# A change to a kernel

A Trainium2 kernel in raw Bass. Each change is traced through the code before it is run; then its result is given, and at the end why.

## The inputs

From the reference program:

~~~python
D_MODEL = 1024
BATCH = 1
SEQ = 512
DEPTH = 1
EPS = 1e-6
HG_HEADS = 8
HG_DK = 128
HG_DV = D_MODEL // HG_HEADS
HG_KW = HG_HEADS * HG_DK
HG_VW = HG_HEADS * HG_DV
HG_CHUNK = 32
CONV_WIDTH = D_MODEL
CONV_K = 31
IN_SIZES = (HG_KW, HG_KW, HG_VW, HG_VW, CONV_WIDTH, CONV_WIDTH, D_MODEL, D_MODEL)
IN_SPLITS = tuple(int(s) for s in np.cumsum(IN_SIZES)[:-1])
N_IN = sum(IN_SIZES)
PEER_HEADS = 8
PEER_NKEYS = 128
PEER_EXPERTS = PEER_NKEYS * PEER_NKEYS
PEER_DQ = 256
PEER_TOPK = 16
PEER_BLOCK = 128
DEPTH_2 = 2
N_MIXERS = 3
HEAD_DIM = 64
BLOCK = 128
D_FF = 4 * D_MODEL
A_HEADS = D_MODEL // HEAD_DIM
A_GROUPS = ((128, 1, 6), (512, 4, 5), (2048, 16, 5))
B_HEADS = D_MODEL // (2 * HEAD_DIM)
C_HEADS = D_MODEL // HEAD_DIM
C_KV_HEADS = 4
C_GROUP = C_HEADS // C_KV_HEADS
GRID_W = 64
ROPE_THETA = 10000.0
AXIS_ROPE_DIM = HEAD_DIM // 2
NUM_BUCKETS = 32
REL_MAX_DISTANCE = 1024
REL_BIAS_HEADS = A_HEADS
_drawn_inputs = setup_inputs
def setup_inputs(seed=0):
    out = dict(first_inputs(seed))
    for name, value in second_inputs(seed + 1).items():
        if name != "x":
            out[name + "_2"] = value
    return out
def setup_inputs(seed=0):
    import zlib
    import numpy as np
    out = dict(_drawn_inputs(seed))
    spreads = {}
    factors = {'ada_b': 2.876,
     'norm1_g': 6.731,
     'hg_norm_g': 8.0,
     'conv_b': 7.927,
     'conv_ln_g': 8.0,
     'conv_ln_b': 8.0,
     'norm2_g': 6.133,
     'norm_mix_g_2': 4.848,
     'norm_final_g_2': 8.237,
     'b_lambda_2': 4.903,
     'b_subln_g_2': 46.441,
     'norm_mlp_g_2': 3.424}
    for name, (base, spread) in spreads.items():
        noise = np.random.default_rng([zlib.crc32(name.encode()), seed]).standard_normal(out[name].shape)
        drawn = base * np.exp(spread * noise) if base else spread * noise
        out[name] = jnp.asarray(drawn.astype(out[name].dtype))
    for name, factor in factors.items():
        out[name] = (out[name] * factor).astype(out[name].dtype)
    return out
~~~

## The kernel

This version passes the check below. Parts that the changes do not touch are left out, as marked.

~~~python
from contextlib import ExitStack, contextmanager
import numpy as np
import concourse.bass as bass
from concourse import mybir
from concourse.alu_op_type import AluOpType as ALU
P = 128
T = 512
D = 1024
KT = D // P
TT = T // P
EPS = 1e-6
HEADS = 8
CONV_K = 31
# ... lines 14 to 25 left out
RING = 4
BANKS = 4
Q_ADA1, Q_HEADS, Q_GATES, Q_WA, Q_WB, Q_WOUT, Q_WQ, Q_PEER = 0, 2, 6, 10, 11, 12, 13, 15
Q_QKV_A, Q_WO_A, Q_MLP_A = 47, 50, 51
Q_QKV_B, Q_WO_B, Q_MLP_B, Q_END = 59, 62, 63, 71
# ... lines 31 to 33 left out
for _name, _w in (("c", 8), ("ada_b", 48), ("norm1", 8), ("lb0", 8), ("lb1", 8), ("hgn", 8), ("conv_w", 8 * CONV_K),
# ... lines 35 to 39 left out
RS_NORM = (0, 10, 11, 12, 13, 14, 23, 24)
# ... lines 41 to 43 left out
class Steps:
# ... lines 45 to 65 left out
    def loop(self, n, per):
        at = self.count
        with self.eng.Fori(0, n) as i:
            self.regs.append((i, per))
            yield i
            self.regs.pop()
        assert self.count - at == per, (self.count - at, per)
        self.count = at + n * per
def build(nc, panels, xT, cols, consts, lmask, keysT, oh, rel, blam, ada_rest, outT, gdram, adram, btab, strips_dram):
# ... lines 75 to 78 left out
    v_, s_, g_, t_ = nc.vector, nc.scalar, nc.gpsimd, nc.tensor
    ctx = ExitStack()
    with ctx:
# ... lines 82 to 90 left out
        ps = ctx.enter_context(nc.psum_tensor("ps", [P, 8, 512], F32))
# ... lines 92 to 94 left out
        ring, ring_r = both("ring", [P, RING, KT, P])
        high_w = sb("high_w", [P, RING, KT, P], F32R)
        sq, sq_r = both("sq", [P, KT, T])
        st = sb("st", [P, 4, T])
        ms, sr, rt, rstd = (st[:, n, :] for n in range(4))
# ... lines 100 to 105 left out
        small = sb("small", [P, 96])
# ... lines 107 to 122 left out
        og, cv, sga, sgb = (view(4096 * n, KT, T) for n in range(4))
        og_r, cv_r, sga_r = parts[:3]
# ... lines 125 to 134 left out
        cvh = part_x
# ... lines 136 to 154 left out
        sg = view(16384, 2, T)
        glu = view(16384 + 1024, T + 32)
# ... lines 157 to 181 left out
        vtok = view(8192, TT, D)
# ... lines 183 to 199 left out
        w_slot = [sem(f"w_slot{i}") for i in range(RING)]
        hi_ready, lo_ready = sem("hi_ready"), sem("lo_ready")
        gemm_done = sem("gemm_done")
        bank_free = [sem(f"bank_free{i}") for i in range(BANKS)]
        x_in, c_in, in_ready = sem("x_in"), sem("c_in"), sem("in_ready")
        og_high, og_low = sem("og_high"), sem("og_low")
        cv_high = sem("cv_high")
        cols_in = sem("cols_in")
        dve_step, ones_set = sem("dve_step"), sem("ones_set")
        sq_ready, u_ready = sem("sq_ready"), sem("u_ready")
        stat_done, rs_ms, rs_sqrt = sem("stat_done"), sem("rs_ms"), sem("rs_sqrt")
# ... lines 211 to 252 left out
        def _(sp):
            for j in range(RING):
                sp.dma_start(ring[:, j], panels[j]).then_inc(w_slot[j], 16)
            with sp.Fori(0, 8 * Q_END // RING - 1) as i:
                for j in range(RING):
                    sp.wait_ge(gemm_done, i * RING + (j + 1))
                    sp.dma_start(ring[:, j], panels[i * RING + (RING + j)]).then_inc(w_slot[j], 16)
# ... lines 260 to 263 left out
        def _(pe):
            not_split = [8 * Q_HEADS]
            def start_panel(q8, j, split, unit=8):
                if unit == 4:
                    pe.wait_ge(lo_ready, q8 * 4 + (j + 1 - not_split[0]))
                    pe.wait_ge(bank_free[j], q8 * 1 + 0)
# ... lines 270 to 272 left out
                else:
                    pe.wait_ge(w_slot[j % RING], q8 * 32 + 16 * (j // RING + 1))
                if not (isinstance(q8, int) and q8 * 2 + j // BANKS == 0):
                    pe.wait_ge(bank_free[j % BANKS], q8 * 2 + j // BANKS)
            def panel(q8, j, x, n=T, unit=8, ready=None, ks=range(KT)):
# ... lines 278 to 281 left out
                for k in ks:
                    if ready:
                        pe.wait_ge(ready[0], ready[1] + k + 1)
                    if split:
                        wh, wl = (w[:, j % RING, k, :] for w in (high_w, ring_r))
                        xh, xl = (part[:, k, :] for part in x)
                        t_.matmul(out, wh, xh, start=(k == 0), stop=False)
                        t_.matmul(out, wh, xl, start=False, stop=False)
                        last = t_.matmul(out, wl, xh, start=False, stop=(k == KT - 1))
                    else:
                        last = t_.matmul(out, ring[:, j % RING, k, :], x[:, k, 0:n], start=(k == 0), stop=(k == KT - 1))
                if ks[-1] == KT - 1:
                    last.then_inc(gemm_done, 1)
# ... lines 295 to 300 stand in the diff
                last.then_inc(stat_done, 1)
            def normed(r):
                return u_ready, KT * (SPLIT_NORM[r] if r < 7 else 6)
# ... lines 304 to 309 stand in the diff
                        ins = t_.matmul(ps[:, 4 + n, :], ones[:], st[:, 1 + (2 * k + n) % 3, :], start=(k == 0), stop=(k == KT - 1))
                        ins.then_inc(stat_done if k == KT - 1 else sq_used, 1)
                    return
                pe.wait_ge(sq_ready, KT * (r + (r > 2) - (r > 3)) + k + 1)
                src = st[:, 1 + k % 3, :] if r in FOLDED else sq[:, k, :]
                ins = t_.matmul(ps[:, 4, :], ones[:], src, start=(k == 0), stop=(k == KT - 1))
                if k == KT - 1:
                    ins.then_inc(stat_done, 1)
                elif r in FOLDED:
# ... lines 319 to 325 left out
            pe.wait_ge(ones_set, 1)
# ... lines 327 to 377 left out
            def head_stat(h):
                pe.wait_ge(rs_ms, h * 1 + RS_HEAD)
                pe.wait_ge(osq_ready, h * 1 + 1)
                t_.matmul(ps[:, 4, :], ones[:], osq[:], start=True, stop=True).then_inc(stat_done, 1)
# ... lines 382 to 414 left out
            with pe.Fori(0, HEADS // 2 - 1) as i:
# ... lines 416 to 422 left out
            def conv_mean(k):
                pe.wait_ge(cv_ready, k + 1)
                ins = t_.matmul(ps[:, 6, :], ones[:], cv[:, k, :], start=(k == 0), stop=(k == KT - 1))
# ... lines 426 to 432 left out
            for j in range(KT):
                panel(Q_WA, j, (sq_r, og_r), ready=None if j else (og_low, 0))
# ... lines 435 to 440 left out
            for j in range(KT):
                panel(Q_WB, j, (cvh, cv_r), ready=None if j else (in_ready, 0))
# ... lines 443 to 446 left out
            for j in range(16):
                panel(Q_WQ + j // 8, j % 8, (uT_r, sq_r), ready=None if j else normed(1))
            for b in range(BANKS):
                pe.wait_ge(bank_free[b], 2 * (Q_WQ + 2))
# ... lines 451 to 459 left out
            for tt in range(TT):
                with pe.Fori(0, 3) as i:
                    for j in range(4):
                        panel(i + (2 * Q_PEER + PER_TILE * tt), j, (uT_r, sq_r), unit=4)
# ... lines 464 to 467 left out
                with pe.Fori(0, 4) as c:
                    for j in range(4):
# ... lines 470 to 477 left out
                        panel(c + (2 * Q_PEER + PER_TILE * tt + 3), j, (uT_r, sq_r), unit=4)
            with pe.Fori(0, 2 * GROUPS - PER_TILE * TT) as i:
                for j in range(4):
                    panel(i + (2 * Q_PEER + PER_TILE * TT), j, (uT_r, sq_r), unit=4)
            pe.wait_ge(g_evac, 130)
            def up(q, r=None):
                for j in range(8):
                    panel(q, j, (uT_r, sq_r), ready=normed(r) if r and j == 0 else None)
# ... lines 486 to 493 left out
            def hidden(s, q8, groups):
                up(q8, 4 if s == 1 else 6)
                with pe.Fori(0, groups // 2 - 1) as i:
# ... lines 497 to 506 left out
            with pe.Fori(0, GROUPS // 2 - 1) as i:
# ... lines 508 to 510 left out
            def attention(s, r, q_qkv, q_wo):
                a = att[s]
                for j in range(16):
                    panel(q_qkv + j // 8, j % 8, (uT_r, sq_r), ready=None if j else normed(r))
                    if j == 0:
                        norm(2 if s == 0 else 5)
                def token_major(j):
                    pe.wait_ge(bank_free[j % BANKS], 2 * (q_qkv + 2) + j // BANKS + 1)
# ... lines 519 to 523 left out
                for j in range(8):
                    panel(q_qkv + 2, j, (uT_r, sq_r))
# ... lines 526 to 529 left out
                for b in range(BANKS):
                    pe.wait_ge(bank_free[b], 2 * (q_qkv + 3))
# ... lines 532 to 561 left out
                def bstat(u):
                    pe.wait_ge(rs_ms, u + RS_B)
# ... lines 564 to 569 left out
                    last.then_inc(stat_done, 1)
# ... lines 571 to 580 left out
                if s == 0:
# ... lines 582 to 584 left out
                    with pe.Fori(0, 3) as i:
# ... lines 586 to 622 left out
        def _(act):
            act.dma_start(cc[:], cols).then_inc(cols_in, 16)
            act.dma_start(hT[:], xT).then_inc(x_in, 16)
            for dst, src in ((cst[:], consts), (ohs, oh), (rbs[:], rel), (lm, lmask), (lam, blam)):
                act.dma_start(dst, src).then_inc(c_in, 16)
            def taken(q8, j):
                act.wait_ge(gemm_done, q8 * 8 + (j + 1))
            def high(q8, j):
                if isinstance(q8, int) and 8 * q8 + j >= 8 * Q_END:
# ... lines 632 to 642 stand in the diff
                if r == 0:
                    if k == 0:
                        act.wait_ge(x_in, 16)
                else:
                    residual_done(r, k)
                if r == 2:
                    for n in range(2):
                        m = 2 * k + n
                        if m >= 3:
                            act.wait_ge(sq_used, m - 2)
                        s_.activation(st[:, 1 + m % 3, :], hT[:, k, :], ACT.Square, scale=col("final", k) if n else 1.0)\
# ... lines 654 to 659 left out
            def high_of(r, k):
                residual_done(2 if r == 3 else r, k)
                s_.activation(uT_r[:, k, :], hT[:, k, :], ACT.Copy, scale=small[:, 64 + k:65 + k] if r == 3 else col(GAIN[r], k))\
# ... lines 663 to 674 left out
            def norm(r):
                for k in range(0 if r == 0 else KT - 1, KT):
                    square(r, k)
                root(RS_NORM[r], r + (r >= 1))
                if r == 1:
                    high_x(r)
            def high_x(r):
# ... lines 682 to 684 left out
                for k in range(KT):
                    act.wait_ge(upre, n + k + 1)
                    if r < 2:
                        ins = s_.activation(uT_r[:, k, :], sq[:, k, :], ACT.Identity, bias=ada[:, 24 * r + k:24 * r + k + 1])
# ... lines 689 to 692 left out
            s_.activation(small[:, 0:8], cc[:, COLS["c"]:COLS["c"] + 8], ACT.Silu).then_inc(silu_c, 1)
            act.wait_ge(lb_sem, 1)
            s_.activation(lbt[:, 0:16], lbt[:, 0:16], ACT.Exp).then_inc(lb_sem, 1)
            act.wait_ge(ones_set, 1)
            norm(0)
            act.wait_ge(tab_done, 1)
            for n in range(4):
                s_.activation(gtab[:, n // 2, (n % 2) * 512:(n % 2) * 512 + 512], ps[0:16, n, :], ACT.Copy, scale=-1.0).then_inc(tab_sb, 1)
# ... lines 701 to 716 left out
            def head_log(t):
                act.wait_ge(rs_ms, t * 1 + (RS_HEAD + 1))
                s_.activation(sr[:], ms[:], ACT.Ln).then_inc(ms_log, 1)
            def head_root(t):
                act.wait_ge(ms_log, t * 1 + 1)
                s_.activation(rt[:], sr[:], ACT.Exp, scale=-0.5).then_inc(rs_sqrt, 1)
            def ada_load(h, n):
                if not (isinstance(h, int) and h * 4 + n < 2):
                    act.wait_ge(ada_used, h * 4 + (n - 1))
                at = ada_rest[4 * h + n:4 * h + n + 1] if isinstance(h, int) else ada_rest[bass.ds(h * 4 + n, 1)]
# ... lines 727 to 730 left out
            def head(h, hh, q8, ahead, before=True, last=False):
# ... lines 732 to 735 left out
                s_.activation(eb[:], ps[:, 0, :], ACT.Sigmoid).then_inc(bank_free[0], 1)
                taken(q8, j0 + 1)
                s_.activation(qb[:, hh, :], ps[:, 1, :], ACT.Copy).then_inc(bank_free[1], 1)
                taken(q8, j0 + 3)
                s_.activation(gb[:, hh, :], ps[:, 3, :], ACT.Silu).then_inc(bank_free[3], 1)
# ... lines 741 to 745 left out
                s_.activation(vb[:, hh], ps[:, 2, :].rearrange("p (a b) -> p a b", a=TT), ACT.Copy).then_inc(bank_free[2], 1)
                if before:
                    head_out(h + (-1))
                    head_log(h + (-1))
                act.wait_ge(b_ready, h * 1 + 1)
                s_.activation(eq[:, P:T], bb[:, P:T], ACT.Exp)
                for n in range(3):
                    s_.activation(ek[:, n * P:(n + 1) * P], bb[:, n * P:(n + 1) * P], ACT.Exp, scale=-1.0,
                                  bias=bb[:, n * P + P - 1:n * P + P])
                s_.activation(small[:, 40:42], bb[:, 2 * P - 1:3 * P:P], ACT.Exp).then_inc(ek_ready, 1)
                if before:
                    head_root(h + (-1))
# ... lines 758 to 778 left out
            def make_strips(c):
                act.dma_start(strips_dram[8 * c:8 * c + 8],
                              bass.AP(tensor=btab.tensor, offset=8 * 1024 * c + P - 1, ap=[[1024, 8], [-1, P], [1, STRIP]]))\
# ... lines 782 to 786 left out
            head(0, 0, Q_HEADS, 2, before=False)
            make_strips(0)
            with act.Fori(0, HEADS // 2 - 2) as i:
                head(i * 2 + 1, 1, i + Q_HEADS, 2)
                head(i * 2 + 2, 0, i + (Q_HEADS + 1), 2)
            head(5, 1, Q_HEADS + 2, 2)
            make_strips(1)
            head(6, 0, Q_HEADS + 3, 2)
            make_strips(2)
# ... lines 796 to 810 stand in the diff
                    act.wait_ge(og_ready, i * 2 + (par + 3))
                    if isinstance(i, int) and par == 0:
                        act.wait_ge(ada_done, 6)
                    s_.activation(sq_r[:, k, :], og[:, k, :], ACT.Copy).then_inc(og_high, 1)
                    taken(q8, j0 + 1)
                    if not (isinstance(i, int) and par == 0):
                        high(q8, j0 + 4)
                    for j, dst in ((2, sga), (3, sgb)):
                        taken(q8, j0 + j)
                        to = dst[:, 2 * i + par:2 * i + par + 1, :] if isinstance(i, int) else dst[:, bass.ds(i * 2 + par, 1), :]
                        s_.activation(to, ps[:, j:j + 1, :], ACT.Sigmoid).then_inc(bank_free[j], 1)
# ... lines 822 to 827 stand in the diff
                taken(Q_WA, j)
                high(Q_WA, j + 3)
            for k in range(KT):
                act.wait_ge(xc_ready, k + 1)
                s_.activation(uT[:, k, :], cv[:, k, :], ACT.Square).then_inc(lnsq_ready, 1)
            for j in range(4, 8):
                if j == 6:
                    root(RS_LN, 1)
                taken(Q_WA, j)
                high(Q_WA, j + 3)
            def conv_high(k):
                act.wait_ge(cvs_ready, k + 1)
                s_.activation(cvh[:, k, :], cv[:, k, :], ACT.Copy).then_inc(cv_high, 1)
            for k in range(KT):
                act.wait_ge(cvn_ready, k + 1)
                s_.activation(cv[:, k, :], cv[:, k, :], ACT.Silu, bias=col("ln_b", k)).then_inc(cvs_ready, 1)
# ... lines 844 to 852 left out
            for j in range(16):
                taken(Q_WQ, j)
                s_.activation(qpeer[:, j, :], ps[:, j % BANKS, :], ACT.Copy).then_inc(bank_free[j % BANKS], 1)
# ... lines 856 to 859 left out
            def early(b4, j):
                act.wait_ge(gemm_done, b4 * 4 + (8 * Q_PEER + j + 1))
                act.wait_ge(a_out, b4 * 64 + (16 * j + 16))
                s_.activation(act_out[:, 0, :], ps[:, j, :], ACT.Gelu).then_inc(bank_free[j], 1)
                k = (j + 3) % RING
                act.wait_ge(w_slot[k], b4 * 16 + (16 * (2 * Q_PEER + (j + 3) // RING) + 16))
                s_.activation(high_w[:, k], ring[:, k], ACT.Copy).then_inc(hi_ready, 1)
                act.wait_ge(bank_free[j], b4 * 1 + (2 * Q_PEER + 1))
                act.dma_start((adram[4 * b4 + j:4 * b4 + j + 1] if isinstance(b4, int) else adram[bass.ds(b4 * 4 + j, 1)]).rearrange("n p t -> p n t"), act_out[:])\
# ... lines 869 to 872 left out
            for tt in range(TT):
# ... lines 874 to 881 left out
                with act.Fori(0, 4) as c:
                    for j in range(4):
                        for par in range(2):
                            act.wait_ge(gmm_done, tt * 32 + c * 8 + (2 * j + par + 3))
                            s_.activation(gbuf[:, :, bass.ds(c * 32 + (8 * j + 4 * par), 4)].rearrange("p i t -> p t i"),
# ... lines 887 to 889 left out
            def gates(g, par):
                for k in range(8):
                    act.dma_start(gi[:, par, k, :].rearrange("p (a t) -> p a t", a=TT),
                                  gdram[:, bass.ds(g * 8 + k, 1)].rearrange("a i j t -> j (i a) t")).then_inc(g_in[par], 16)
            def fetch(m8, j, first=False):
                if not first:
                    act.wait_ge(hid_ready[0], m8 * 8 + (j - 3))
                act.dma_start(gel[:, j % 4:j % 4 + 1, :], adram[bass.ds(m8 * 8 + j, 1)].rearrange("n p t -> p n t")
                              if not isinstance(m8, int) else adram[8 * m8 + j:8 * m8 + j + 1].rearrange("n p t -> p n t"))\
                   .then_inc(a_in[j % 4], 16)
            def up(s, q, g, par, first=False):
                for j in range(8):
                    if first and j == 1:
                        root(RS_NORM[4 if s == 1 else 6], 5 if s == 1 else 7)
# ... lines 904 to 906 left out
                    s_.activation(gel[:, j % 4, :], ps[:, j % BANKS, :], ACT.Relu).then_inc(bank_free[j % BANKS], 1)
# ... lines 908 to 912 left out
            def hidden(s, q8, groups):
                up(s, q8, 0, 0, first=True)
                with act.Fori(0, groups // 2 - 1) as i:
# ... lines 916 to 932 left out
            def early_last(n):
# ... lines 934 to 937 left out
                s_.activation(st[:, j, :], ps[:, j, :], ACT.Gelu).then_inc(bank_free[j], 1)
                high(Q_PEER + b4 // 2, 4 * (b4 % 2) + j + 3)
                act.wait_ge(bank_free[j], b4 + (2 * Q_PEER + 1))
# ... lines 941 to 962 left out
            with act.Fori(0, GROUPS // 2 - 2) as i:
# ... lines 964 to 968 left out
            def attention(s, r, q_qkv):
                a = att[s]
                def token_major(j):
                    act.wait_ge(vt_done, 8 * s + j + 1)
                    s_.activation(vtok[:, :, j * P:(j + 1) * P], ps[:, 4 + j % 2, :].rearrange("p (a b) -> p a b", a=TT),
                                  ACT.Copy).then_inc(vt_sb, 1)
                for j in range(24):
                    taken(q_qkv, j)
                    high(q_qkv, j + 3)
# ... lines 978 to 984 stand in the diff
                if s == 0:
                    act.wait_ge(strips_out, 64)
                def strips(u, hh):
                    act.dma_start(strip[:, hh:hh + 1, :], strips_dram[bass.ds(u + s * A_HEADS, 1) if not isinstance(u, int) else slice(u + s * A_HEADS, u + s * A_HEADS + 1)].rearrange("u p y -> p u y"))\
                       .then_inc(strip_in[s][hh], 16)
                def exp(n, par, hh, qt):
                    act.wait_ge(a["nm_ready"], n * 8 + (4 * hh + qt + 1))
                    s_.activation(pb[:, par, hh, qt, :], pb[:, par, hh, qt, :], ACT.Exp, bias=nm[:, 2 * par + hh, qt:qt + 1], scale=-1.0,
                                  accum_out=zt[:, 2 * par + hh, qt:qt + 1]).then_inc(a["p_ready"], 1)
# ... lines 994 to 1002 left out
                def out_a(n, hh, u):
                    act.wait_ge(a["av_done"], u * 1 + 1)
                    rows = slice(64 * hh, 64 * hh + 64)
                    s_.activation(qT[rows, bass.ds(n, 1), :] if not isinstance(n, int) else qT[rows, n:n + 1, :],
                                  ps[rows, 6 + hh, :], ACT.Copy).then_inc(a["o_ready"], 1)
                def copied_b(u):
# ... lines 1009 to 1011 left out
                    act.wait_ge(stat_done, u + RS_B)
                    s_.activation(sq[:, 0, :], sq[:, 1 + u % 2, :], ACT.Square).then_inc(bsq_ready, 1)
                def root_b(u):
                    act.wait_ge(rs_ms, u + (RS_B + 1))
                    s_.activation(sr[:], ms[:], ACT.Ln).then_inc(b_log, 1)
                    act.wait_ge(b_log, u + 1)
                    s_.activation(rt[:], sr[:], ACT.Exp, scale=-0.5).then_inc(rs_sqrt, 1)
# ... lines 1019 to 1036 left out
                def stage_qk(n, par):
                    sl = slice(n, n + 1) if isinstance(n, int) else bass.ds(n, 1)
                    s_.activation(qs[:, par:par + 1, :], qT[:, sl, :], ACT.Copy).then_inc(a["staged"], 1)
                    s_.activation(ks[:, par:par + 1, :], kT[:, sl, :], ACT.Copy).then_inc(a["staged"], 1)
                def stage_v(n, par):
                    vsl = slice(n * P, n * P + P) if isinstance(n, int) else bass.ds(n * P, P)
# ... lines 1043 to 1063 left out
                for b in range(BANKS):
                    act.wait_ge(bank_free[b], 2 * (q_qkv + 3))
                act.wait_ge(vt_sb, 8 * s + 8)
                if s == 0:
# ... lines 1068 to 1072 left out
                    with act.Fori(0, 2) as i:
# ... lines 1074 to 1108 left out
        def _(ve):
# ... lines 1110 to 1112 left out
            def evacuated(q8, j):
                ve.wait_ge(bank_free[j % BANKS], q8 * 2 + (j // BANKS + 1))
            def carry_waits():
                ve.sem_inc(carried, 1)
            def newton(idx, out=rstd):
                ve.wait_ge(rs_sqrt, idx * 1 + 1)
                S.done(v_.scalar_tensor_tensor(out=out[:], in0=rt[:], scalar=-0.5, in1=rt[:], op0=ALU.mult, op1=ALU.mult))
                S.done(v_.tensor_tensor(out[:], out[:], ms[:], ALU.mult))
                S.done(v_.scalar_tensor_tensor(out=out[:], in0=out[:], scalar=1.5, in1=rt[:], op0=ALU.add, op1=ALU.mult))
            def rsqrt(idx, width, bank=4, out=rstd):
                ve.wait_ge(stat_done, idx * 1 + 1)
                v_.tensor_scalar(ms[:], ps[:, bank, :], 1.0 / width, EPS, ALU.mult, ALU.add).then_inc(rs_ms, 1)
                newton(idx, out)
            def split_to(high, low, src):
                S.done(v_.tensor_scalar(high, src, 1.0, None, ALU.mult))
                return v_.tensor_tensor(low, src, high, ALU.subtract)
# ... lines 1129 to 1131 left out
            def low_x(r):
                for k in range(KT):
                    ve.wait_ge(x_high, KT * SPLIT_NORM[r] + k + 1)
                    v_.scalar_tensor_tensor(out=(sq_r if r else ulo)[:, k, :], in0=sq[:, k, :],
                                            scalar=ada[:, 24 * r + k:24 * r + k + 1], in1=uT_r[:, k, :],
                                            op0=ALU.add, op1=ALU.subtract).then_inc(u_ready, 1)
            GAIN = {4: "mlp0", 5: "mix1", 6: "mlp1"}
            def low_of(r, k):
                ve.wait_ge(x_high, KT * SPLIT_NORM[r] + k + 1)
                v_.scalar_tensor_tensor(out=sq_r[:, k, :], in0=hT[:, k, :],
                                        scalar=small[:, 64 + k:65 + k] if r == 3 else col(GAIN[r], k), in1=uT_r[:, k, :],
                                        op0=ALU.mult, op1=ALU.subtract).then_inc(u_ready, 1)
# ... lines 1144 to 1150 left out
            def norms_2_3():
                ve.wait_ge(stat_done, RS_NORM[3] + 1)
                rsqrt(RS_NORM[2], D, out=sr)
                S.done(v_.tensor_tensor(ms[:], sr[:], sr[:], ALU.mult))
                S.done(v_.scalar_tensor_tensor(out=ms[:], in0=ps[:, 5, :], scalar=1.0 / D, in1=ms[:], op0=ALU.mult, op1=ALU.mult))
                v_.tensor_scalar(ms[:], ms[:], EPS, None, ALU.add).then_inc(rs_ms, 1)
                newton(RS_NORM[3])
                S.done(v_.tensor_tensor(rstd[:], rstd[:], sr[:], ALU.mult))
            def norm(r, gain):
                rsqrt(RS_NORM[r], D)
                for k in range(KT):
                    scaled(r, k, gain)
# ... lines 1163 to 1168 stand in the diff
            l0 = cc[:, COLS["lb0"]:COLS["lb0"] + 8]
            l1 = cc[:, COLS["lb1"]:COLS["lb1"] + 8]
            S.done(v_.tensor_tensor(lbt[:, 16:24], l0, l1, ALU.max))
            S.done(v_.tensor_tensor(lbt[:, 0:8], l0, lbt[:, 16:24], ALU.subtract))
            v_.tensor_tensor(lbt[:, 8:16], l1, lbt[:, 16:24], ALU.subtract).then_inc(lb_sem, 1)
            def bounds():
                ve.wait_ge(lb_sem, 2)
                S.done(v_.tensor_tensor(lbt[:, 16:24], lbt[:, 0:8], lbt[:, 8:16], ALU.add))
                S.done(v_.reciprocal(lbt[:, 16:24], lbt[:, 16:24]))
                S.done(v_.tensor_tensor(small[:, 8:16], lbt[:, 0:8], lbt[:, 16:24], ALU.mult))
                S.done(v_.tensor_scalar(small[:, 16:24], small[:, 8:16], -1.0, 1.0, ALU.mult, ALU.add))
            def lambdas():
                ve.wait_ge(c_in, 16 * 5)
                for n in range(2):
                    S.done(v_.tensor_tensor_reduce(out=lamt[:], in0=lam[:, 2 * n, :], in1=lam[:, 2 * n + 1, :], scale=1.0, scalar=0.0,
                                                   op0=ALU.mult, op1=ALU.add, accum_out=lamc[:, n:n + 1]))
                v_.tensor_scalar(subc[:], col("subln"), 1.0 - LAMBDA_INIT, None, ALU.mult).then_inc(lb_sem, 1)
            def gain_of(r):
                if r == 1:
                    S.done(v_.tensor_tensor(small[:, 64:72], cc[:, COLS["final"]:COLS["final"] + 8], cc[:, COLS["mix0"]:COLS["mix0"] + 8],
                                            ALU.mult))
                name = "norm1" if r == 0 else "norm2"
                S.done(v_.tensor_scalar(small[:, 48:56], ada[:, 24 * r + 8:24 * r + 16], 1.0, None, ALU.add))
                S.done(v_.tensor_tensor(small[:, 24 + 8 * r:32 + 8 * r], small[:, 48:56], cc[:, COLS[name]:COLS[name] + 8], ALU.mult))
            def ada_bias(first):
                return cc[:, COLS["ada_b"] + first:COLS["ada_b"] + first + 8] if isinstance(first, int) \
                    else cc[:, bass.ds(first + COLS["ada_b"], 8)]
            def ada_out(nth, bank, done=None):
                ve.wait_ge(ada_done, nth * 1 + 1 if done is None else done)
                to = ada[:, 8 * nth:8 * nth + 8] if isinstance(nth, int) else ada[:, bass.ds(nth * 8, 8)]
                v_.tensor_tensor(to, ps[:, bank, 0:8], ada_bias(nth * 8), ALU.add).then_inc(ada_evac, 1)
            ve.wait_ge(silu_c, 1)
            for n in range(16):
                s, k = n // 8, n % 8
                ve.wait_ge(w_slot[n % RING], 16 * (n // RING + 1))
                rows = ring[:, n % RING].rearrange("p a b -> p (a b)")
                if k == 0:
                    ins = v_.tensor_scalar(ada_front[:, s, :], rows, small[:, 0:1], None, ALU.mult)
                else:
                    ve.wait_ge(gemm_done, n)
                    ins = v_.scalar_tensor_tensor(out=ada_front[:, s, :], in0=rows, scalar=small[:, k:k + 1], in1=ada_front[:, s, :],
# ... lines 1210 to 1213 left out
                if n == 7:
                    rsqrt(0, D)
# ... lines 1216 to 1219 left out
                if 9 <= n < 14:
                    for c in ((0, 1), (2, 3), (4, 5), (6,), (7,))[n - 9]:
                        scaled(0, c, lambda k: small[:, 24 + k:25 + k])
# ... lines 1223 to 1231 left out
            def head_mean(t):
                ve.wait_ge(stat_done, t * 1 + (RS_HEAD + 1))
                v_.tensor_scalar(ms[:], ps[:, 4, :], 1.0 / P, EPS, ALU.mult, ALU.add).then_inc(rs_ms, 1)
            def head_gate(t, hh):
                ve.wait_ge(rs_sqrt, t * 1 + (RS_HEAD + 1))
                S.done(v_.scalar_tensor_tensor(out=rstd[:], in0=rt[:], scalar=-0.5, in1=rt[:], op0=ALU.mult, op1=ALU.mult))
                S.done(v_.tensor_tensor(rstd[:], rstd[:], ms[:], ALU.mult))
                S.done(v_.scalar_tensor_tensor(out=rstd[:], in0=rstd[:], scalar=1.5, in1=rt[:], op0=ALU.add, op1=ALU.mult))
                ve.wait_ge(o_copied, t * 1 + 2)
                S.done(v_.scalar_tensor_tensor(out=osc, in0=ob[:], scalar=cc[:, t + COLS["hgn"]:t + COLS["hgn"] + 1] if isinstance(t, int)
                                               else cc[:, bass.ds(t * 1 + COLS["hgn"], 1)], in1=rstd[:],
                                               op0=ALU.mult, op1=ALU.mult))
                to = og[:, t:t + 1, :] if isinstance(t, int) else og[:, bass.ds(t, 1), :]
                v_.tensor_tensor(to, osc.unsqueeze(1), gb[:, hh, :].unsqueeze(1), ALU.mult).then_inc(og_ready, 1)
            def ada_add(h, hh, n):
                ve.wait_ge(ada_in[n % 2], h * 32 + 16 * (n // 2 + 1))
                k = 4 * hh + n
                for half in range(2):
                    part = ada_in_buf[n % 2][:, 0, T * half:T * half + T]
                    if k == 0:
                        ins = v_.tensor_scalar(ada_sum[half], part, small[:, 0:1], None, ALU.mult)
                    else:
                        if half == 0:
                            ve.wait_ge(ada_used, h * 4 + n)
                        ins = v_.scalar_tensor_tensor(out=ada_sum[half], in0=part, scalar=small[:, k:k + 1], in1=ada_sum[half],
                                                      op0=ALU.mult, op1=ALU.add)
                ins.then_inc(ada_used, 1)
            def head(h, hh, q8, before=True, sets=None):
                j0 = 4 * hh
                evacuated(q8, j0)
                v_.tensor_scalar(fb[:], eb[:], small[:, bass.ds(h * 1 + 16, 1)], small[:, bass.ds(h * 1 + 8, 1)],
# ... lines 1263 to 1271 left out
                def differences(n):
                    l, r, m = seg(bb, LEVELS[n])
                    dl, dr, _ = seg(db[:, n % 2, :], LEVELS[n])
                    v_.tensor_tensor(dl, m, l, ALU.subtract)
                    v_.tensor_tensor(dr, r, m, ALU.subtract).then_inc(d_ready, 1)
                if before:
                    head_mean(h + (-1))
# ... lines 1279 to 1289 left out
                v_.tensor_scalar(qoff[:, 2, :], qoff[:, 3, :], small[:, 41:42], None, ALU.mult)
                v_.tensor_scalar(koff[:, 3, :], koff[:, 0, :], small[:, 40:41], None, ALU.mult).then_inc(off_ready, 1)
                if before:
                    head_gate(h + (-1), 1 - hh)
# ... lines 1294 to 1319 left out
                        level_out(n - 2)
                for n in (5, 6, 7):
                    level_out(n)
            ve.wait_ge(u_ready, KT)
            head(0, 0, Q_HEADS, before=False)
            with S.loop(HEADS // 2 - 2, 16) as i:
                head(i * 2 + 1, 1, i + Q_HEADS)
                head(i * 2 + 2, 0, i + (Q_HEADS + 1), sets=i + 2)
            head(5, 1, Q_HEADS + 2)
# ... lines 1329 to 1346 stand in the diff
                    acc = [ps[:, 5, :], ps[:, 7, :]]
                    S.mark(v_.tensor_scalar(acc[0], glu[:, 0:T], tap(0), cc[:, bass.ds(k1 * 1 + COLS["conv_b"], 1)], ALU.mult, ALU.add))
                    S.mark(v_.tensor_scalar(acc[1], glu[:, 1:1 + T], tap(1), None, ALU.mult))
                    for n in range(2, CONV_K):
                        S.wait_but_last()
# ... lines 1352 to 1365 stand in the diff
            S.done(v_.tensor_scalar(mu[:], ps[:, 6, :], 1.0 / D, None, ALU.mult))
            for k in range(KT):
                v_.tensor_tensor(cv[:, k, :], cv[:, k, :], mu[:], ALU.subtract).then_inc(xc_ready, 1)
            gated(3)
            rsqrt(RS_LN, D)
            for k in range(KT):
                v_.scalar_tensor_tensor(out=cv[:, k, :], in0=cv[:, k, :], scalar=col("ln_g", k), in1=rstd[:],
# ... lines 1373 to 1381 stand in the diff
                ve.wait_ge(bank_free[j % BANKS], 2 * Q_WB + j // BANKS + 1)
                S.done(v_.tensor_tensor(sga[:, j, :], sga[:, j, :], sgb[:, j, :], ALU.add))
                split_to(uT_r[:, j, :], sga_r[:, j, :], sga[:, j, :]).then_inc(m_ready, 1)
            def residual(q8, j, gain=None):
                taken(q8, j)
                if gain is not None:
                    ins = v_.scalar_tensor_tensor(out=hT[:, j, :], in0=ps[:, j % BANKS, :], scalar=ada[:, gain + j:gain + j + 1],
                                                  in1=hT[:, j, :], op0=ALU.mult, op1=ALU.add)
                else:
                    ins = v_.tensor_tensor(hT[:, j, :], ps[:, j % BANKS, :], hT[:, j, :], ALU.add)
                ins.then_inc(bank_free[j % BANKS], 1)
# ... lines 1393 to 1395 left out
            norm(1, lambda k: small[:, 32 + k:33 + k])
            def best(values_of, spare, vals, idx, first=False):
                S.done(v_.max(vals[:, 0:8], values_of))
                v_.max_index(idx[:, 0:8], vals[:, 0:8], values_of)
                S.done(v_.match_replace(spare, vals[:, 0:8], values_of, LOWEST))
                S.done(v_.max(vals[:, 8:16], spare))
                return v_.max_index(idx[:, 8:16], vals[:, 8:16], spare)
            for tt in range(TT):
# ... lines 1404 to 1431 left out
                v_.tensor_tensor(g3, tops[:], tops[:, :, 0:1].broadcast_to([P, PEER_HEADS, TOPK]), ALU.subtract).then_inc(gate_in, 1)
# ... lines 1433 to 1438 left out
                with S.loop(16, 4) as i:
                    for par in range(2):
                        ve.wait_ge(gmm_done, i * 2 + (tt * 32 + par + 1))
                        four = slice(4 * par, 4 * par + 4)
                        def of_slots(n):
                            return slotP[:, n, bass.ds(i * 8 + 4 * par, 4)].unsqueeze(2).broadcast_to([P, 4, P])
# ... lines 1445 to 1467 left out
            def hidden(s, q8, groups):
                up(s, q8, 0, 0)
                with S.loop(groups // 2 - 1, 48 if s else 32) as i:
# ... lines 1471 to 1486 left out
            with S.loop(GROUPS // 2 - 1, 32) as i:
# ... lines 1488 to 1491 left out
            def attention(s, q_qkv):
                a = att[s]
                if s:
                    rsqrt(RS_NORM[5], D)
                for j in range(24):
# ... lines 1497 to 1506 left out
                    ins.then_inc(bank_free[j % BANKS], 1)
# ... lines 1508 to 1517 left out
                def unit(n, par, hh, qt):
                    ve.wait_ge(a["lg_done"], n * 8 + (4 * hh + qt + 1))
                    carry_waits()
                    v_.tensor_tensor_reduce(out=pb[:, par, hh, qt, :], in0=ps[:, qt, :],
                                            in1=strip[:, hh, P * (3 - qt):P * (3 - qt) + T], scale=1.0, scalar=-LOWEST,
                                            op0=ALU.add, op1=ALU.min,
                                            accum_out=nm[:, 2 * par + hh, qt:qt + 1]).then_inc(a["nm_ready"], 1)
                def scale(n, par, hh, qt):
# ... lines 1526 to 1529 left out
                def head_a(n, par, hh):
                    strip_wait(n, hh)
                    for qt in range(TT):
                        unit(n, par, hh, qt)
                        if qt:
                            scale(n, par, hh, qt - 1)
                    scale(n, par, hh, TT - 1)
                    h = n * 2 + hh
                    sl = slice(h, h + 1) if isinstance(h, int) else bass.ds(h, 1)
                    S.mark(v_.tensor_scalar(zs[:, 0, sl, :], nm[:, 2 * par + hh, :].unsqueeze(1), -1.0, None, ALU.mult))
                    S.mark(v_.tensor_copy(zs[:, 1, sl, :], zt[:, 2 * par + hh, :].unsqueeze(1)))
                def ratio_b(n):
# ... lines 1542 to 1544 left out
                    v_.scalar_tensor_tensor(out=zeps[:, n, :], in0=z[0], scalar=EPS * P, in1=z[0], op0=ALU.mult,
# ... lines 1546 to 1551 left out
                def mean_b(u):
                    ve.wait_ge(stat_done, u + (RS_B + 1))
                    v_.tensor_scalar(ms[:], ps[:, 7, :], 1.0 / P, None, ALU.mult).then_inc(rs_ms, 1)
# ... lines 1555 to 1574 left out
                if s == 0:
                    with S.loop(4, 4 * 6) as i:
# ... lines 1577 to 1584 left out
                    v_.tensor_tensor(zs[:, 0], zs[:, 0], gm[:, 0, :].unsqueeze(1).broadcast_to([P, A_HEADS, TT]), ALU.subtract).then_inc(a["lse"], 1)
# ... lines 1586 to 1599 left out
                    for k in range(KT):
# ... lines 1601 to 1606 left out
                        if k:
                            ve.wait_ge(o_high, k)
                            v_.tensor_tensor(qT_r[:, k - 1, :], qT[:, k - 1, :], kT_r[:, k - 1, :], ALU.subtract).then_inc(a["oT_ready"], 1)
                    ve.wait_ge(o_high, KT)
                    v_.tensor_tensor(qT_r[:, 7, :], qT[:, 7, :], kT_r[:, 7, :], ALU.subtract).then_inc(a["oT_ready"], 1)
# ... lines 1612 to 1623 left out
            rsqrt(RS_NORM[4], D)
            hidden(1, Q_MLP_A, 4)
            ve.wait_ge(lb_sem, 4)
            S.done(v_.tensor_tensor(lamc[:, 2:3], lamc[:, 1:2], lamc[:, 0:1], ALU.subtract))
# ... lines 1628 to 1630 left out
            rsqrt(RS_NORM[6], D)
# ... lines 1632 to 1634 left out
        def _(po):
            for s in (v_free, og_ready, gmm_done, g_evac, att[0]["pt_ready"], att[1]["pt_ready"], att[0]["o_ready"]):
                po.sem_inc(s, 2)
            for s in bank_free:
                po.sem_inc(s, 4)
            for s in (f_ready, lvl_evac, o_copied, att[1]["o_ready"]):
                po.sem_inc(s, 1)
            for s in (g_out, a_out):
                po.sem_inc(s, 16)
            def low(i, j):
                po.wait_ge(hi_ready, i * RING + (j + 1))
                g_.tensor_tensor(ring_r[:, j], ring[:, j], high_w[:, j], ALU.subtract).then_inc(lo_ready, 1)
            def second_attention():
                a = att[1]
                for b in range(BANKS):
                    po.wait_ge(bank_free[b], 2 * Q_WO_B)
                po.wait_ge(vt_sb, 16)
# ... lines 1652 to 1654 left out
                for n in range(B_HEADS):
                    if n + 2 < B_HEADS:
                        po.wait_ge(a["lg_done"], 8 * n + 8)
# ... lines 1658 to 1660 left out
                    if n + 2 < B_HEADS:
                        po.wait_ge(a["av_done"], n + 1)
# ... lines 1663 to 1665 left out
            def stage_qk(a, n):
                g_.tensor_copy(qs[:, n % 2, :], qT[:, n, :]).then_inc(a["staged"], 1)
                g_.tensor_copy(ks[:, n % 2, :], kT[:, n, :]).then_inc(a["staged"], 1)
            def stage_v(a, n):
                g_.tensor_copy(vs[:, n % 2], vtok[:, :, n * P:(n + 1) * P]).then_inc(a["v_staged"], 1)
            def low_b(a, u):
                po.wait_ge(b_high, u + 1)
                g_.tensor_tensor(qT_r[:, u, :], act_out[:, 0, :], kT_r[:, u, :], ALU.subtract).then_inc(a["oT_ready"], 1)
            at_b = 8 * (Q_WO_B - Q_HEADS) // RING
            at_gates = 8 * (Q_GATES - Q_HEADS) // RING
# ... lines 1676 to 1689 stand in the diff
            low(at_b, RING - 1)
            with po.Fori(0, N_SPLIT // RING - at_b - 1) as i:
                for j in range(RING):
                    low(i + (at_b + 1), j)
def lay_out(inputs):
    f = {k: np.asarray(v) for k, v in inputs.items()}
    def pan(w):
        K, N = w.shape
        return w.reshape(K // D, KT, P, N // P, P).transpose(0, 3, 2, 1, 4)
# ... lines 1699 to 1723 left out
    conv = f["conv_w"][0].reshape(CONV_K, KT, P).transpose(2, 1, 0).reshape(P, KT * CONV_K)
# ... lines 1725 to 1730 left out
    s_, t_ = np.arange(P)[:, None], np.arange(P)[None, :]
# ... lines 1732 to 1754 left out
def kernel(**inputs):
# ... lines 1756 to 1771 left out
    return np.ascontiguousarray(np.asarray(y).transpose(2, 1, 0).reshape(1, T, D))
~~~

## The check

Each version is built for the chip and then run in the instruction-level simulator with its race detector on. The run must end, and the outputs must be finite and agree with the reference within bounds. A version can fail by a data race, a semaphore race, a deadlock, NaN or inf, wrong values, a read of memory that it has not written, or a refusal by the build. The simulator fills memory that was never written with NaN and refuses most reads of bytes that still belong to an earlier tile.

## Change 1, to the kernel above

~~~diff
--- before.py
+++ after.py
@@ -295,6 +295,7 @@
             def stat(idx, tiles, ready, at):
                 if idx:
                     pe.wait_ge(rs_ms, idx)
+                    pe.wait_ge(rs_sqrt, idx)
                 for k, tile in enumerate(tiles):
                     pe.wait_ge(ready, at + k + 1)
                     last = t_.matmul(ps[:, 4, :], ones[:], tile, start=(k == 0), stop=(k == len(tiles) - 1))
@@ -304,6 +305,7 @@
             def square_sum(r, k):
                 if k == 0:
                     pe.wait_ge(rs_ms, RS_NORM[r])
+                    pe.wait_ge(rs_sqrt, RS_NORM[r])
                 if r == 2:
                     for n in range(2):
                         pe.wait_ge(sq_ready, KT * r + 2 * k + n + 1)
@@ -632,11 +634,17 @@
                     return
                 act.wait_ge(w_slot[j % RING], q8 * 32 + 16 * (j // RING + 1))
                 s_.activation(high_w[:, j % RING], ring[:, j % RING], ACT.Copy).then_inc(hi_ready, 1)
-            def root(idx, n):
+            def root(idx, n, merged=False):
+                if idx == 0:
+                    act.wait_ge(ones_set, 2)
                 s_.activation(small[:, 94:95], ones[:, 0:1], ACT.Abs_reciprocal_sqrt).then_inc(warm, 1)
                 act.wait_ge(warm, n + 1)
-                act.wait_ge(rs_ms, idx + 1)
-                s_.activation(rt[:], ms[:], ACT.Abs_reciprocal_sqrt).then_inc(rs_sqrt, 1)
+                if merged:
+                    act.wait_ge(rs_ms, idx + 1)
+                    s_.activation(rt[:], ms[:], ACT.Abs_reciprocal_sqrt).then_inc(rs_sqrt, 1)
+                    return
+                act.wait_ge(stat_done, idx + 1)
+                s_.activation(rt[:], ps[:, 4, :], ACT.Abs_reciprocal_sqrt, scale=1.0 / D, bias=small[:, 95:96]).then_inc(rs_sqrt, 1)
             def residual_done(r, k):
                 act.wait_ge(bank_free[k % BANKS], 2 * LAST[r] + k // BANKS + 1)
             def square(r, k):
@@ -796,15 +804,13 @@
             head(7, 1, Q_HEADS + 3, 2, last=True)
             make_strips(3)
             head_out(7)
-            head_log(7)
-            head_root(7)
             def gates_pair(i):
                 q8 = i + Q_GATES
                 for par in range(2):
                     j0 = 4 * par
                     taken(q8, j0)
                     act.wait_ge(bank_free[1], q8 * 2 + par)
-                    s_.activation(sg[:, 0, :], ps[:, 0, :], ACT.Sigmoid).then_inc(bank_free[0], 1)
+                    s_.activation(sg[:, 1, :], ps[:, 0, :], ACT.Sigmoid).then_inc(bank_free[0], 1)
                     if not (isinstance(i, int) and par == 0):
                         high(q8, j0 + 3)
                     k = slice(2 * i + par, 2 * i + par + 1) if isinstance(i, int) else bass.ds(i * 2 + par, 1)
@@ -822,6 +828,8 @@
                         if not (isinstance(i, int) and par == 0 and j == 2):
                             high(q8, j0 + j + 3)
             gates_pair(0)
+            head_log(7)
+            head_root(7)
             with act.Fori(0, KT // 2 - 1) as i:
                 gates_pair(i + 1)
             for j in range(4):
@@ -978,7 +986,7 @@
                     if j == 0:
                         root(RS_NORM[2 if s == 0 else 5], 3 if s == 0 else 6)
                     if j == 1 and s == 0:
-                        root(RS_NORM[3], 4)
+                        root(RS_NORM[3], 4, merged=True)
                     if j > 16:
                         token_major(j - 17)
                 token_major(7)
@@ -1163,6 +1171,7 @@
                 if r in SPLIT_NORM:
                     low_x(r)
             v_.memset(ones[:], 1.0).then_inc(ones_set, 1)
+            v_.memset(small[:, 95:96], EPS).then_inc(ones_set, 1)
             ve.wait_ge(ones_set, 1)
             S.done(v_.memset(sd[:], 0.0))
             ve.wait_ge(cols_in, 16)
@@ -1329,18 +1338,16 @@
             head(6, 0, Q_HEADS + 3, sets=4)
             head(7, 1, Q_HEADS + 3)
             ada_out(5, 5)
-            head_mean(7)
-            head_gate(7, 1)
             PAD = CONV_K - 1
             S.done(v_.memset(glu[:, 0:PAD], 0.0))
-            with S.loop(KT // 2, 2 * CONV_K) as i:
+            def conv_pair(i):
                 q8 = i + Q_GATES
                 for par in range(2):
                     j0 = 4 * par
                     k1 = i * 2 + par
                     taken(q8, j0 + 1)
                     evacuated(q8, j0)
-                    v_.tensor_tensor(glu[:, PAD:PAD + T], ps[:, 1, :], sg[:, 0, :], ALU.mult).then_inc(bank_free[1], 1)
+                    v_.tensor_tensor(glu[:, PAD:PAD + T], ps[:, 1, :], sg[:, 1, :], ALU.mult).then_inc(bank_free[1], 1)
                     ve.wait_ge(bank_free[1], q8 * 2 + (par + 1))
                     def tap(n):
                         return cc[:, bass.ds(k1 * CONV_K + (COLS["conv_w"] + n), 1)]
@@ -1352,14 +1359,22 @@
                         if n < CONV_K - 1:
                             S.mark(v_.scalar_tensor_tensor(out=acc[n % 2], in0=glu[:, n:n + T], scalar=tap(n), in1=acc[n % 2],
                                                            op0=ALU.mult, op1=ALU.add))
-                    c = cv[:, bass.ds(k1, 1), :]
+                    c = cv[:, bass.ds(k1 * 1, 1), :]
                     S.done(v_.scalar_tensor_tensor(out=c, in0=glu[:, PAD:PAD + T].unsqueeze(1), scalar=tap(PAD), in1=ps[:, 5:6, :],
                                                    op0=ALU.mult, op1=ALU.add))
                     v_.tensor_tensor(c, c, ps[:, 7:8, :], ALU.add).then_inc(cv_ready, 1)
                     ve.wait_ge(cv_ready, k1 * 1 + 1)
+            conv_pair(0)
+            head_mean(7)
+            head_gate(7, 1)
+            with S.loop(KT // 2 - 1, 2 * CONV_K) as i:
+                conv_pair(i + 1)
             def gated(j):
                 taken(Q_WA, j)
                 v_.tensor_tensor(sga[:, j, :], sga[:, j, :], ps[:, j % BANKS, :], ALU.mult).then_inc(bank_free[j % BANKS], 1)
+            def conv_low(k):
+                ve.wait_ge(cv_high, k + 1)
+                v_.tensor_tensor(cv_r[:, k, :], cv[:, k, :], cvh[:, k, :], ALU.subtract).then_inc(in_ready, 1)
             for j in range(3):
                 gated(j)
             ve.wait_ge(mean_done, 1)
@@ -1373,9 +1388,10 @@
                                         op0=ALU.mult, op1=ALU.mult).then_inc(cvn_ready, 1)
                 if k % 2:
                     gated(4 + k // 2)
-            for k in range(KT):
-                ve.wait_ge(cv_high, k + 1)
-                v_.tensor_tensor(cv_r[:, k, :], cv[:, k, :], cvh[:, k, :], ALU.subtract).then_inc(in_ready, 1)
+                if k >= 2:
+                    conv_low(k - 2)
+            for k in range(KT - 2, KT):
+                conv_low(k)
             for j in range(KT):
                 taken(Q_WB, j)
                 v_.tensor_tensor(sgb[:, j, :], sgb[:, j, :], ps[:, j % BANKS, :], ALU.mult).then_inc(bank_free[j % BANKS], 1)
@@ -1676,14 +1692,17 @@
             with po.Fori(0, at_gates) as i:
                 for j in range(RING):
                     low(i, j)
+            for j in range(RING):
+                low(at_gates, j)
             for k in range(KT):
                 for j in range(RING):
-                    low(at_gates + k, j)
-                po.wait_ge(og_high, k + 1)
-                g_.tensor_tensor(og_r[:, k, :], og[:, k, :], sq_r[:, k, :], ALU.subtract).then_inc(og_low, 1)
-            with po.Fori(0, at_b - at_gates - KT) as i:
+                    if j == 2:
+                        po.wait_ge(og_high, k + 1)
+                        g_.tensor_tensor(og_r[:, k, :], og[:, k, :], sq_r[:, k, :], ALU.subtract).then_inc(og_low, 1)
+                    low(at_gates + 1 + k, j)
+            with po.Fori(0, at_b - at_gates - KT - 1) as i:
                 for j in range(RING):
-                    low(i + (at_gates + KT), j)
+                    low(i + (at_gates + KT + 1), j)
             for j in range(RING - 1):
                 low(at_b, j)
             second_attention()
~~~

### Trace

1. Hunks in diff order.
 - PE `stat` and `square_sum`: an added wait on `rs_sqrt`.
 - ACT `root`: reads `ps[:, 4, :]` after `stat_done` with bias `small[:, 95:96]`, unless `merged`.
 - ACT tail of the heads: `head_log(7)` and `head_root(7)` move behind `gates_pair(0)`; the sigmoid goes to `sg[:, 1]`.
 - ACT attention: `merged=True` for `RS_NORM[3]`.
 - DVE: memset of `small[:, 95:96]`, a second `ones_set` increment.
 - DVE conv: `conv_pair(0)` is peeled and runs before `head_mean(7)` and `head_gate(7)`; a loop of 3 follows.
 - DVE `conv_low`: two trips behind the layer-norm scaling.
 - Pool: `low` regrouped around the `og_low` work.

2. Bias column. `small` is `[P, 96]`, so column 95 exists, and 94 is the warm-up output. DVE writes it and raises `ones_set` to 2; `root` with idx 0 waits for 2, and later roots follow on the same engine. The memset to `ones` comes first on the same FIFO, so `ones_set >= 1` still means `ones` is written. Scale and a `[P,1]` bias are legal for ACTIVATE, and ScalarE may read fp32 PSUM. This closes.

3. Does every unmerged root want width D and bank 4? `RS_NORM = (0, 10, 11, 12, 13, 14, 23, 24)`, and `RS_LN` falls at 9, after eight heads at 1 to 8. Those norms use `rsqrt(..., D)` with bank 4. Norm 3 takes its value from `ms` built out of banks 4 and 5, and it has `merged=True`. Heads use `head_log` and `head_root`, and `head_log` still reads `ms`. The values agree with the earlier path.

4. Could `rt` be overwritten while DVE still reads it? The old wait on `rs_ms` ordered this. For idx 9, `stat_done >= 10` needs squares of `cv`, whose centring on DVE follows `head_gate(7)`. For idx 10, 13, 14, 23 and 24 the squares depend on later DVE residuals. For idx 11, `rt` is `st[:, 2]`, also a square slot: m=13 uses `1 + 13 % 3 = 2`. The `stat_done` increment to 12 comes from m=14, and the Trainium skill's TensorE page says matmuls complete in program order, so m=13 has been read. The m=15 slot is `st[:, 1]`, untouched by ACT. DVE writes `sr` only after `stat_done >= 13`. Idx 12 keeps the `rs_ms` wait. No open write remains on `rt`.

5. Can PE overwrite bank 4 under the new ACT read? Increments of `rs_sqrt`: norm 0 gives 1, eight heads give 9, LN gives 10, norm 1 gives 11, norms 2 and 3 give 13, norm 4 gives 14, norm 5 gives 15, eight B units give 23, norm 6 gives 24, norm 7 gives 25. Waits: `stat` at 9 wants 9; `square_sum` wants 10, 11, 13, 14, 23 and 24. Each count is produced before that statistic, with no circle. `head_stat(0)` has no such wait, but the head inputs follow `newton(0)`, which waited for `rs_sqrt >= 1`. `token_major` also uses banks 4 and 5, after QKV evacuations that follow `norms_2_3`. All increments come from ACT, so no wait can be met by another engine's increment.

6. Bank 4 has two readers. DVE `rsqrt` waits `stat_done >= idx + 1`, and ACT `root` waits for the same value. For norm 0 nothing separates `v_.tensor_scalar(ms[:], ps[:, bank, :], ...)` from the activation on `ps[:, 4, :]`. Both only read, so no byte depends on their order. The Trainium skill's PSUM page says read against read in one bank and quadrant raises a collision on the chip. The check names a bank conflict too. Whether its detector counts two reads is not settled by the printed lines. This stays the serious risk.

7. Deferred head 7. `conv_pair(0)` writes banks 5 and 7 before `head_gate(7)` waits for `o_copied`. Could `head_out(7)` still read one of them? `evacuated(6, 0)` wants `bank_free[0] >= 13`, raised by the ACT sigmoid queued behind `head_out(7)` on a strict FIFO. That closes for ACT reads. `ada_out(5, 5)` precedes on DVE.

8. Is there a circle between ACT and DVE? ACT in `gates_pair(0)` waits `bank_free[1] >= 12`, then 13 from DVE's first `glu` write, and `og_ready >= 3` and 4, meaning `og` 0 and 1. None needs the deferred `head_mean(7)` or `head_gate(7)`. DVE's pair 0 needs the sigmoids and, through `taken`, PE's gate panels 1 and 5. Head 7's `og` is needed at `og_ready >= 10`, in pair 3. `head_log(7)` waits for `head_mean(7)`, issued after pair 0. There is no circle.

9. Scratch. `sg` takes two tiles of 512, and `glu` starts at +1024, so `sg[:, 1]` ends where `glu` begins. Slot 1 is rewritten at par 1 only after `bank_free[1] >= 13`, when the old one was read. `glu`, `cv`, `sga` and `sgb` are written before `head_gate(7)` reads `ob`, `gb` and `osc`; the head buffers' placement is left out, so no overlap can be shown.

10. Loop counts. Pair 0 plus 3 trips gives k1 = 0,1, then 2..7. Each trip has `2 * CONV_K` steps as before; the four steps of `head_gate` lie outside the loop. `k1 * 1` is an ordinary index expression.

11. Pool order. `at_gates` = 8*4/4 = 8. Group 8 runs first, then groups 9 to 16, then the loop from 17 to `at_b - 1`: nothing is skipped. At k=0, `low(9, 0)` and `low(9, 1)` are gate panels 4 and 5, whose highs `gates_pair(0)` skips as already issued, then `og_high >= 1`. Panel 6's high comes after panel 3 is taken, independent of `og_low`. At k=1, panels 8 and 9 get highs after `og_high` 2, from taken panels 5 and 6, already lowered. At k=7, WA panels 0 and 1 need gate panels up to 6 of the last eight; WA panel 0 needs `og_low` 8, which follows. No cycle.

12. `conv_low(k - 2)` wants `cv_high >= k - 1` while `cvn_ready` stands at k+1. ACT can supply it if its high copy trails by one; the calling lines 844 onward are left out. `cv_r` is a different part from `og_r`, which the WA matmuls read. `in_ready` still comes in k order.

13. Weighing. Counts, Pool order and the PSUM overwrites close. The riskiest new access is ACT's read of `ps[:, 4, :]`; its overwrite is closed by `pe.wait_ge(rs_sqrt, RS_NORM[r])`, while its coincidence with DVE's read remains a risk on any schedule. With no write in that pair and nothing else open in the printed code, a pass is the likelier forecast.

Verdict before the run: it passes the check (chance of passing: 62 in 100).

### Result

The version failed with a data race.

~~~text
PsumBankConflict: PSUM bank conflict (core 0): DVE READ(ps) and the earlier Activation READ(ps) both use PSUM bank 4, partitions 0-31, and nothing orders them: the earlier instruction is Activation instruction #19 and engine DVE is only synchronized with Activation instructions through #17.
Prior Instruction I-11546 : ACT Activation wait:S[stat_done]>=1 out=[dt.float32@st_set+1024:[[2048, 128], [1, 512]]] in=[dt.float32@ps_set+2048:[[4096, 128], [1, 512]], dt.float32@small_set+95:[[96, 128], [1, 1]], 0.0009765625, 0] func=ActivationFunctionType.Abs_reciprocal_sqrt  update:S[rs_sqrt]++1
Current Instruction I-16027 : DVE TensorScalarPtr wait:S[stat_done]>=1 out=[dt.float32@st_set:[[2048, 128], [1, 512]]] in=[dt.float32@ps_set+2048:[[4096, 128], [1, 512]], 0.0009765625, 0.000001] op0=AluOpType.mult reverse0=False op1=AluOpType.add reverse1=False apply_transpose=False is_tensor_scalar_addr=False is_scalar_tensor_tensor=False is_tensor_tensor_scan=False negate_second_output=False  update:S[rs_ms]++1
~~~

## Trying a fix

Step 6 found it: Activation #19 reads `ps[:, 4, :]` in `root`, DVE is synchronized only through #17, and both instructions wait for `stat_done >= 1`. In `rsqrt`, a DVE wait for `rs_sqrt` at `idx + 1` before its read orders every unmerged pair and keeps the direct root.

~~~diff
--- before.py
+++ after.py
@@ -1130,4 +1130,5 @@
             def rsqrt(idx, width, bank=4, out=rstd):
                 ve.wait_ge(stat_done, idx * 1 + 1)
+                ve.wait_ge(rs_sqrt, idx * 1 + 1)
                 v_.tensor_scalar(ms[:], ps[:, bank, :], 1.0 / width, EPS, ALU.mult, ALU.add).then_inc(rs_ms, 1)
                 newton(idx, out)
~~~

Each unmerged `root` raises `rs_sqrt` without needing `rs_ms`, so the wait makes no circle; `newton` already blocked DVE on that count. `norms_2_3` reaches bank 4 through `rsqrt`, and its merged root keeps the old order. `rs_ms` now also implies that the ACT read is finished. The remaining risk is a second fault hidden by this early stop: head 7's deferred buffers may overlap `glu` or `cv` in left-out views. Chance of passing: 72 in 100.

The patched version passed the check.

The pass confirms that ordering the two readers clears the conflict. The added `rs_sqrt` wait cures it, and step 6's common release is gone; this version was not run on a chip. DVE's `ms` now waits for ScalarE's root, so those two can no longer overlap. The overlap of `glu` or `cv` with head 7's buffers, feared in the forecast, was a guess at left-out views; the run reported none.

## Why change 1 failed

Two engines on one PSUM bank and quadrant collide, reads against reads included, as the Trainium skill's PSUM page says. Before the change `act.wait_ge(rs_ms, idx + 1)` protected these lines: ScalarE started after DVE's read and took `rt` from `ms`, which is SBUF.

A chip would be harmed if the reads overlap, which nothing prevents once both waits are met: that page measured ScalarE-read with VectorE-read raising `PSUM_COLLISION` (status 1004), with mostly wrong data for the readers.

The trace in hindsight. Step 6 found the exact pair and cited the right rule, then left it with "Whether its detector counts two reads is not settled by the printed lines". Step 13 turned that into "With no write in that pair ... a pass is the likelier forecast". The assumption was that two reads might be exempt. Step 6 also says "The check names a bank conflict too", which is false: the printed check names a data race and no bank conflict, and the run reported the conflict as a data race. The cited page's collision rule also means that "Both only read, so no byte depends on their order" does not hold on the chip. Two waits on `stat_done` with the same count gave no order, and that should have decided the forecast for a failure.

The moved `head_log(7)` and `conv_pair(0)`, the Pool regrouping and `conv_low` are kept in the patched version, so what steps 7, 8, 11 and 12 say of them agrees with its result. The PE waits on `rs_sqrt`, the bias column and the `merged` argument are kept too, which agrees with steps 2, 3 and 5.

To carry over. When a change lets a second engine read a PSUM bank straight away instead of an SBUF value derived from it, look for an order between the two readers themselves; two waits on the same semaphore count give none, and read against read in one quadrant of a bank still conflicts.
